# A change to a kernel

A Trainium2 kernel in Tile. Each change is traced through the code before it is run; then its result is given, and at the end why.

## The inputs

From the reference program:

~~~python
D_MODEL = 1024
BATCH = 1
SEQ = 512
DEPTH = 1
PLE_DIM = 256
ATTN_HEADS = 8
ATTN_KV_HEADS = 2
ATTN_HEAD_DIM = 64
ATTN_GROUPS = ATTN_HEADS // ATTN_KV_HEADS
WINDOW = 128
ATTN_BLOCK = 128
ROPE_THETA = 10000.0
DN_HEADS = 4
DN_HEAD_DIM = 128
DN_CONV = 4
DN_CHUNK = 64
D_FF = 4 * D_MODEL
EPS = 1e-6
ATTN_Q = ATTN_HEADS * ATTN_HEAD_DIM
ATTN_KV = ATTN_KV_HEADS * ATTN_HEAD_DIM
DN_W = DN_HEADS * DN_HEAD_DIM
MIX_WIDTH = ATTN_Q + DN_W
SPLIT_SIZES = (ATTN_Q, ATTN_KV, ATTN_KV, DN_W, DN_W, DN_W, DN_W, DN_HEADS, DN_HEADS)
D_IN = sum(SPLIT_SIZES)
CONV_CH = 3 * DN_W
RET_HEADS = 4
RET_DK = 128
RET_DV = 256
RET_CHUNK = 128
DIFF_HEADS = 4
DIFF_DK = 128
DIFF_DV = 256
Q_BLOCK = 128
N_GROUPS = 4
EXPERTS_PER_GROUP = 8
N_EXPERTS = 32
TOP_K = 2
D_EXPERT = 512
MOE_BLOCK = 128
RET_QK = 512
RET_V = 1024
DIFF_QK = 1024
DIFF_V = 1024
IN_OFFSETS = (512, 1024, 2048, 3072, 4096, 5120, 6144, 7168)
D_IN_2 = 8192
_drawn_inputs = setup_inputs
def setup_inputs(seed=0):
    out = dict(first_inputs(seed))
    for name, value in second_inputs(seed + 1).items():
        if name != "x":
            out[name + "_2"] = value
    return out
def setup_inputs(seed=0):
    import zlib
    import numpy as np
    out = dict(_drawn_inputs(seed))
    spreads = {}
    factors = {'sinks': 4.029,
     'norm_ple': 12.241,
     'lam_k2_2': 2.759,
     'diff_norm_2': 3.633,
     'b_router_expert_2': 3.697,
     'norm_final_2': 8.466,
     'b_router_group_2': 3.398}
    for name, (base, spread) in spreads.items():
        noise = np.random.default_rng([zlib.crc32(name.encode()), seed]).standard_normal(out[name].shape)
        drawn = base * np.exp(spread * noise) if base else spread * noise
        out[name] = __import__('jax').numpy.asarray(drawn.astype(out[name].dtype))
    for name, factor in factors.items():
        out[name] = (out[name] * factor).astype(out[name].dtype)
    return out
~~~

## The kernel

This version passes the check below. Parts that the changes do not touch are left out, as marked.

~~~python
from contextlib import ExitStack
import numpy as np
import concourse.bass as bass
import concourse.tile as tile
from concourse import mybir
from concourse._compat import with_exitstack
F32 = mybir.dt.float32
F32R = mybir.dt.float32r
I32 = mybir.dt.int32
AF = mybir.ActivationFunctionType
ALU = mybir.AluOpType
AX = mybir.AxisListType
PSUM = bass.MemoryType.PSUM
P = 128
S = 512
NT = S // P
D = 1024
KT = D // P
# ... lines 19 to 25 stand in the diff
WARM = (12, 14, 5)
THEN = 0
SILU = 1
ORDER = (0, 1, 2, 3, 4, 5)
STEPS = (0, 1, 2, 3, 4, 5, "r01", 6, 7, "s0", "s1", "r23", "s2", "s3")
BYPOOL = (0, 2)
# ... lines 32 to 52 stand in the diff
        if runs and k == runs[-1][0] + runs[-1][2] and m[k] == runs[-1][1] + runs[-1][2]:
            runs[-1][2] += 1
        else:
            runs.append([k, m[k], 1])
# ... lines 57 to 68 left out
_CONSTS1 = [("madd", 128), ("lev", 7 * 128), ("utri", 128), ("sel_last", 128), ("mask_s", 256)]
_CONSTSR = [("cos1", 512)]
_CONSTSS = [("sin1", 512)]
# ... lines 72 to 78 stand in the diff
        off[k] = (n, w)
        n += w
    return off, n
_GROUPS = {"c0": _CONSTS0, "c1": _CONSTS1, "cr": _CONSTSR, "cs": _CONSTSS, "c3": _CONSTS3, "c4": _CONSTS4, "c5": _CONSTS5, "c2": _CONSTS2}
_COFF = {g: _offsets(spec) for g, spec in _GROUPS.items()}
_CGRP = {k: g for g, spec in _GROUPS.items() for k, _ in spec}
def _const_tables():
    f32 = np.float32
    p = np.arange(P)[:, None]
    x = np.arange(P)[None, :]
    t = {}
    t["ident"] = (p == x).astype(f32)
    t["madd"] = np.where(p <= x, 0.0, NEG).astype(f32)
    lev = []
    for i in range(7):
        s = 1 << i
        lev.append(((x // (2 * s) == p // (2 * s)) & ((x // s) % 2 == 1) & ((p // s) % 2 == 0)).astype(f32))
    t["lev"] = np.concatenate(lev, 1)
    t["utri"] = (p <= x).astype(f32)
    t["sel_last"] = np.broadcast_to((p == P - 1), (P, P)).astype(f32)
    half = 32
    inv = (f32(1.0) / (f32(10000.0) ** (np.arange(half, dtype=f32) * f32(2.0 / 64)))).astype(f32)
    ang = (np.arange(S, dtype=f32)[None, :] * inv[np.arange(P) % half][:, None]).astype(f32)
    sgn = np.where((np.arange(P) % 64) < half, -1.0, 1.0)[:, None]
    t["cos1"] = np.cos(ang.astype(np.float64)).astype(f32)
    t["sin1"] = (np.sin(ang.astype(np.float64)) * sgn).astype(f32)
    xw = np.arange(256)[None, :]
    t["mask_s"] = np.where((xw > p) & (xw <= p + P), 0.0, NEG).astype(f32)
    xd = np.arange(512)[None, :]
    t["mask_d"] = np.where(xd <= 384 + p, 0.0, NEG).astype(f32)
    gamma = (1.0 - np.exp2(-5.0 - np.arange(4))).astype(f32).astype(np.float64)
    rel = (xd - p).astype(np.float64)
    t["ret"] = np.concatenate(
        [np.where(rel >= 0, np.exp(np.log(g) * np.maximum(rel, 0.0)), 0.0) * (128.0 ** -0.5) for g in gamma],
        1).astype(f32)
    inv2 = (f32(10000.0) ** (-np.arange(0, 128, 2, dtype=f32) / f32(128))).astype(f32)
# ... lines 115 to 122 stand in the diff
    u["iota_g"] = np.broadcast_to(np.arange(4, dtype=f32)[None] - f32(NE // 8), (P, 4))
    u["iota_s"] = np.broadcast_to(np.arange(P, dtype=f32)[None], (P, P))
# ... lines 125 to 134 stand in the diff
    k, n = w.shape
    return np.ascontiguousarray(w.reshape(k // P, P, n // P, P).transpose(1, 2, 0, 3)).reshape(P, -1)
def _col(v):
    return v.reshape(-1, P).T
def _bc(v):
    v = np.asarray(v).reshape(1, -1)
    return np.broadcast_to(v, (P, v.shape[1]))
def _pack(I):
    A = {}
    I = {k: np.asarray(v) for k, v in I.items()}
    A["xT"] = np.ascontiguousarray(I["x"][0].T.reshape(KT, P, S).transpose(1, 0, 2)).reshape(P, -1)
    A["pT"] = np.ascontiguousarray(I["p"][0, 0].T.reshape(2, P, S).transpose(1, 0, 2)).reshape(P, -1)
    w = I["w_in"][0]
    aq, ak, av, dq, dk, dv, dz, db, da = np.split(w, np.cumsum([512, 128, 128, 512, 512, 512, 512, 4, 4])[:-1], axis=1)
    order = [0, 4, 1, 5, 2, 6, 3, 7]
    aq = aq.reshape(D, 8, 64)[:, order].reshape(D, 512)
    dba = np.concatenate([db, da, np.zeros((D, 120), w.dtype)], 1)
    A["w_in"] = _wt(np.concatenate([dba, av, dk, dq, dv, ak, aq, dz], 1))
    wo = I["w_o"][0]
    wo = np.concatenate([wo[:512].reshape(8, 64, D)[order].reshape(512, D), wo[512:]], 0)
    A["w_o"] = np.concatenate([_wt(wo[:512]), _wt(wo[512:])], 1)
# ... lines 156 to 166 left out
    parts = []
# ... lines 168 to 226 left out
    for _ in main:
        i += 1
        for _ in range(n * i // steps - n * (i - 1) // steps):
            next(fill, None)
    for _ in fill:
        pass
class K:
# ... lines 234 to 238 left out
        self.ps = ctx.enter_context(tc.tile_pool(name="ps", bufs=4, space=PSUM))
        self.right = ctx.enter_context(ExitStack())
        self.wp = self.right.enter_context(self.pool("wp", "right"))
        self.hp = self.right.enter_context(self.pool("hp", "right"))
    def pool(self, name, side=None):
        return self.tc.tile_pool(name=name, bufs=1, side=side, reuse_waits="tile")
    def acc(self, name="acc"):
        return self.ps.tile([P, 512], F32, name=name, tag="acc", bufs=3)
    def pt(self, name="pt"):
        return self.ps.tile([P, 512], F32, name=name, tag="pt", bufs=5)
# ... lines 249 to 251 left out
    def c(self, name, a=0, b=None):
        g = _CGRP[name]
        o, w = _COFF[g][0][name]
        return self.ct[g][:, o + a:o + (w if b is None else b)]
# ... lines 256 to 258 left out
    def split(self, hi, lo, src, scale=None):
# ... lines 260 to 268 left out
    def wload(self, name, i):
        raw = self.wp.tile([P, 1024], F32, name="wraw", bufs=2)
# ... lines 271 to 273 left out
        hi = self.wp.tile([P, 1024], F32R, name="whi", bufs=3)
        lo = self.wp.tile([P, 1024], F32R, name="wlo", bufs=3)
# ... lines 276 to 279 left out
    def mm3(self, ps, w, uh, ul, off=0, start=True, stop=True):
# ... lines 281 to 283 left out
        for k in range(n):
            ws = slice(off + k * P, off + (k + 1) * P)
# ... lines 286 to 288 left out
    def led(self, w, uh, ul, at, fin, ps=None):
        ps = self.acc() if ps is None else ps
# ... lines 291 to 297 left out
    def rsqrt(self, pool, src, m, scale, name):
# ... lines 299 to 307 left out
        for _ in range(3):
            nc.vector.scalar_tensor_tensor(t, o, -0.5, o, op0=ALU.mult, op1=ALU.mult)
            nc.vector.tensor_mul(t, t, ms)
            last = nc.vector.scalar_tensor_tensor(o, t, 1.5, o, op0=ALU.add, op1=ALU.mult)
# ... lines 312 to 316 left out
    def rowbc(self, ps, col, n=NT):
# ... lines 318 to 323 left out
        ps = self.pt("keep")
        for _ in range(n):
            self.nc.tensor.matmul(ps[:, :P], self.ones, self.c("ident"), start=True, stop=True)
    def transposes(self, ps, srcs, ident=None):
# ... lines 328 to 331 left out
        self.ws = {0: self.wload("w_in", 0)}
# ... lines 333 to 335 left out
        self.ws[10] = self.wload("w_in", 10)
# ... lines 337 to 370 left out
    def wide(self, name):
        return self.r8.tile([P, 2048], F32, name=name, tag="r8", bufs=8)
    def norm_begin(self, gname, ap, nb=6, between=None, both=False):
# ... lines 374 to 397 left out
        def finish():
# ... lines 399 to 404 left out
            last = nc.scalar.activation(rb, pb, AF.Copy)
# ... lines 406 to 408 left out
    def mixer1(self):
        nc, tc, T = self.nc, self.tc, self.T
        with ExitStack() as es:
# ... lines 412 to 417 left out
            ws = {0: self.wsplit(self.ws[0])}
# ... lines 419 to 443 left out
            G = self.gates(ap, gb)
# ... lines 445 to 524 left out
            held = []
            for n in range(KT):
# ... lines 527 to 531 left out
                if n < NPART:
                    part = [avT, *aq][n]
# ... lines 534 to 585 left out
        be = ap.tile([P, 16], F32, name="begc")
# ... lines 587 to 606 left out
    def delta(self, ap, kT, qT, vb, G, oT):
        nc = self.nc
        H = 4
# ... lines 610 to 617 left out
        def each(ps, f):
            for h in range(H):
                a, b = f(h)
                last = nc.tensor.matmul(ps[:, h * P:(h + 1) * P], a, b, start=True, stop=True)
            return last.ins
        def prep(c):
            sl = slice(c * P, (c + 1) * P)
            col = lambda n: G[n][:, c * 4:(c + 1) * 4]
# ... lines 626 to 653 left out
            nc.vector.tensor_mul(kb, r4(pk2), bch(col("be")))
# ... lines 655 to 736 left out
    def delta_out(self, ap, oT, z, dh, dl, tmp):
        nc = self.nc
        H = 4
# ... lines 740 to 747 left out
    def sliding(self, ap, akT, aqT, avT, tmp):
# ... lines 749 to 754 left out
        col = lambda n: ap.tile([P, 4], F32, name=n, bufs=2)
# ... lines 756 to 799 left out
    def mlp(self, pp):
        nc, tc, T = self.nc, self.tc, self.T
        with ExitStack() as es:
# ... lines 803 to 811 left out
            def ada_(j):
                raw = ap.tile([P, 2 * D], F32, name="adaw", bufs=2)
# ... lines 814 to 819 left out
            for c in range(4):
                ah, al = [], []
                def up(ps):
                    t = ap.tile([P, S], F32, name="relu", tag="tmp", bufs=6)
                    last = nc.vector.scalar_tensor_tensor(t, ps, 0.0, rb, op0=ALU.max, op1=ALU.mult)
                    rooted[:] = [getattr(last, "ins", last)]
                    nc.scalar.activation(t, t, AF.Square)
                    h = ap.tile([P, S], F32R, name="ah", tag="act", bufs=20)
                    l = ap.tile([P, S], F32R, name="al", tag="act", bufs=20)
                    self.split(h, l, t)
                    ah.append(h)
                    al.append(l)
# ... lines 832 to 853 left out
                for n in range(KT):
                    ps = self.acc()
                    self.mm3(ps, self.wtile("w_down", c * KT + n), ah, al)
                    last = nc.vector.tensor_add(self.hT[n], self.hT[n], ps)
# ... lines 858 to 864 left out
    def ple(self):
        nc, tc, T = self.nc, self.tc, self.T
        with ExitStack() as es:
            ap = es.enter_context(self.pool("ple"))
            ph, pl = [[t[:, k * S:(k + 1) * S] for k in range(2)] for t in self.p2]
# ... lines 870 to 915 left out
            parts = [(st, self.ones[:, :1], slice(i, i + 1)) for i, st in enumerate((s1, s2))]
# ... lines 917 to 945 left out
            for k in range(KT):
# ... lines 947 to 952 left out
                last = nc.vector.scalar_tensor_tensor(ul[k], t, sh1[:, k:k + 1], uh[k].bitcast(F32), op0=ALU.add,
# ... lines 954 to 962 left out
    def rope_tables(self, ap):
        nc = self.nc
        if True:
# ... lines 966 to 974 left out
            rest = 2.0 * np.pi
            for _ in range(6):
                m, e = np.frexp(rest)
                part = float(np.ldexp(np.round(m * 256.0), int(e) - 8))
# ... lines 979 to 987 left out
    def mixer2(self):
        nc, tc, T = self.nc, self.tc, self.T
        uh, ul = self.u2
        H = 4
        scale = float(128.0 ** -0.5)
        with ExitStack() as es:
# ... lines 994 to 998 left out
            col = lambda n, m=4: ap.tile([P, m], F32, name=n, bufs=2)
# ... lines 1000 to 1015 left out
            def values(v):
                ws = [self.wtile("w_in2", pos[0] + i) for i in range(2)]
                pos[0] += 2
                for b in range(2):
                    ps = self.acc()
                    for j in range(2):
                        tok = slice((2 * b + j) * P, (2 * b + j + 1) * P)
# ... lines 1023 to 1079 left out
            def diff(q, k, v, oh, ol):
                aT = ap.tile([P, NT, S], F32, name="aT", tag="aT", bufs=1)
                held = {}
# ... lines 1083 to 1085 left out
                    s = [ap.tile([P, S], F32, name="ds", tag="ds", bufs=4) for _ in range(2)]
# ... lines 1087 to 1101 left out
                def turn(n):
                    nk = (n + 1) * P
                    s = held.pop(n)
                    pp = self.pt("pdt")
                    self.transposes(pp, [s[:, kt * P:(kt + 1) * P] for kt in range(n + 1)])
                    nc.scalar.activation(aT[:, 0:n + 1, n * P:(n + 1) * P],
                                         pp[:, :nk].rearrange("p (k q) -> p k q", q=P), AF.Copy)
# ... lines 1109 to 1180 left out
            dead = [ap.tile([P, S], F32, name="mo", tag=g, bufs=4) for g in ("ds", "oc") for _ in range(4)]
            dead += cut(ap.tile([P, NT, S], F32, name="mo", tag="aT", bufs=1).rearrange("p t s -> p (t s)"))
            for _ in range(2):
                dead += cut(ap.tile([P, NT, 256], F32, name="mo", tag="v", bufs=2).rearrange("p t d -> p (t d)"), 2)
# ... lines 1185 to 1189 left out
            for n in range(KT):
# ... lines 1191 to 1196 left out
                nc.vector.scalar_tensor_tensor(self.hT[n], ps, g1[:, n:n + 1], self.hT[n], op0=ALU.mult, op1=ALU.add)
            for k in range(KT):
                self.dbg(f"x1_{k}", self.hT[k])
    def moe(self):
        nc, tc, T = self.nc, self.tc, self.T
        with ExitStack() as es:
            mo = self.mo = es.enter_context(self.pool("mo"))
            with ExitStack() as sc:
                rp = sc.enter_context(self.pool("route", "right"))
                self.scraps = [[t, 0] for t in (self.cs, self.sn)]
                self.scraps += [[self.wp.tile([P, 1024], F32, name="scrap", tag=g, bufs=n), 0]
# ... lines 1208 to 1213 left out
                self.rows()
                self.x1_rows(1)
                with ExitStack() as self.late:
                    self.tables(rp, self.route(rp))
# ... lines 1218 to 1229 stand in the diff
                    nc.scalar.activation(self.g2[:, b * 512:(b + 1) * 512], pg, AF.Copy)
                    h = slice(b * HALF, (b + 1) * HALF)
                    nc.vector.tensor_copy(self.g2h[h], self.g2[h, b * 512:(b + 1) * 512])
                self.experts()
    def eload(self, src):
        raw = self.wide("eraw") if self.nraw % (8 + NMORE) < 8 else self.spare()
        self.nraw += 1
        last = self.nc.sync.dma_start(raw, src)
        self.loaded = getattr(last, "ins", last)
        return raw
    def spare(self):
        return self.extra.tile([P, 2048], F32, name="spare", bufs=NMORE)
    def scrap(self, ap, shape, name, dt=F32):
        m = int(np.prod(shape))
        for x in self.scraps:
            if x[1] + m <= x[0].shape[1]:
                t = x[0][:, x[1]:x[1] + m]
                x[1] += m
                if len(shape) > 1:
                    names = [f"x{i}" for i in range(len(shape))]
                    t = t.rearrange(f"p ({' '.join(names)}) -> p {' '.join(names)}",
                                    **dict(zip(names[1:], shape[1:])))
# ... lines 1252 to 1257 left out
    def u_slot(self, name):
        return self.hp.tile([P, S], F32, name=name, tag="u", bufs=16)
    def router_begin(self):
        nc = self.nc
        sh2 = self.mod[:, 3 * KT:4 * KT]
# ... lines 1263 to 1271 left out
        self.sh2 = sh2
# ... lines 1273 to 1295 left out
        ps = self.pt("ps_ss")
# ... lines 1297 to 1305 left out
    def route(self, ap):
        nc = self.nc
        V = nc.vector
# ... lines 1309 to 1312 left out
        b3 = lambda x, m: x.unsqueeze(2).to_broadcast([P, x.shape[1], m])
        gl = self.lg[:, :, 0:4]
        gm, gs, ge = t(NT), t(NT), t(NT, 4)
        V.tensor_reduce(gm, gl, axis=AX.X, op=ALU.max)
        eq, gi = t(NT, 4), t(NT)
        io = self.c("iota_g").unsqueeze(1).to_broadcast([P, NT, 4])
        V.tensor_tensor(eq, gl, b3(gm, 4), op=ALU.is_equal)
        V.tensor_mul(eq, eq, io)
        V.tensor_reduce(gi, eq, axis=AX.X, op=ALU.min)
        V.tensor_tensor(eq, eq, b3(gi, 4), op=ALU.is_equal)
# ... lines 1323 to 1336 left out
        V.tensor_tensor(oh, ioe, ea, op=ALU.is_equal)
        V.tensor_tensor(lt, ioe, ea, op=ALU.is_gt)
# ... lines 1339 to 1352 left out
        with self.tc.issue_after(ends.ins):
            self.keep(WARM[0])
        pm = t(NT, 2, NE)
        V.tensor_mul(pm, oh4, pr[:, :NT * NE].rearrange("p (t e) -> p t e", t=NT).unsqueeze(2)
                     .to_broadcast([P, NT, 2, NE]))
        V.tensor_reduce(lt[:, :, 0], pm.rearrange("p t k e -> p (t k) e"), axis=AX.X, op=ALU.add)
        dest = ap.tile([P, 2 * NT], I32, name="dest")
        V.tensor_copy(dest, lt[:, :, 0])
        ab = ap.tile([P, 2, 2 * NT], I32, name="ab")
# ... lines 1362 to 1369 stand in the diff
        V.tensor_tensor(ob, self.c("iota_e", 0, 8).unsqueeze(1).to_broadcast([P, 2 * NT, 8]), b3(ab[:, 0, :], 8),
# ... lines 1371 to 1381 stand in the diff
        last = V.tensor_copy(self.slot, pt[:, 0:8])
        self.late.enter_context(self.tc.issue_after(getattr(last, "ins", last)))
# ... lines 1384 to 1386 left out
        def weigh():
            gt = gs
            V.tensor_sub(ge, gl, b3(gm, 4))
# ... lines 1390 to 1394 left out
            last = nc.scalar.activation(w[:, :, 1:2], w[:, :, 1:2], AF.Exp)
            if SILU:
                with self.tc.issue_after(last.ins):
                    nc.scalar.activation(self.mo.tile([P, 1], F32, name="warm2"), self.ones[:, 0:1], AF.Silu)
            V.tensor_scalar_add(w[:, :, 0:1], w[:, :, 1:2], 1.0)
            V.reciprocal(w[:, :, 0:1], w[:, :, 0:1])
            V.tensor_mul(w[:, :, 0:1], w[:, :, 0:1], gt.unsqueeze(2))
            V.tensor_mul(w[:, :, 1:2], w[:, :, 1:2], w[:, :, 0:1])
            sw = self.mo.tile([P, 8, 2], I32, name="sw")
            wk, wr, ow = self.wk, t(2 * NT), self.ow
# ... lines 1405 to 1408 left out
                    V.tensor_sub(wr, wr if k else wf, wk[:, k, :].bitcast(F32))
            V.tensor_mul(ow, ob.unsqueeze(2).to_broadcast([P, 2 * NT, 3, 8]),
# ... lines 1411 to 1417 stand in the diff
            nc.sync.dma_start(self.tab.rearrange("(b p) c -> p b c", p=P), sw)
        return weigh
    def rows(self):
        nc = self.nc
        for t in range(NT):
            row = self.wp.tile([P, D], F32, name="h2row", tag="whi" if t % 2 else "wlo", bufs=3)
            for b in range(2):
                pp = self.acc("ph2")
                half = row[:, b * 512:(b + 1) * 512]
                self.transposes(pp, [self.xg[4 * b + k][:, t * P:(t + 1) * P] for k in range(4)])
                nc.scalar.activation(half, pp, AF.Identity, scale=self.r_ffn[:, t:t + 1])
            self.dbg(f"hr_{t}", row)
            nc.sync.dma_start(self.h2d[t * P:(t + 1) * P, :], row)
    def x1_rows(self, b):
        nc = self.nc
        for t in range(NT):
            pp = self.acc("px1")
            self.transposes(pp, [self.hT[4 * b + k][:, t * P:(t + 1) * P] for k in range(4)])
            x = self.u_slot("x1row")
            nc.scalar.activation(x, pp, AF.Copy)
            self.rowed = nc.sync.dma_start(self.x1d[t * P:(t + 1) * P, b * 512:(b + 1) * 512], x).ins
    def tables(self, ap, then):
        nc = self.nc
        V = nc.vector
        n = [0]
        def t(*shape, dt=F32):
            n[0] += 1
            return self.scrap(ap, shape, f"tb{n[0]}", dt)
        io = self.c("iota_e")
        cn = t(NE)
        V.tensor_sub(cn, self.se[:, NE:2 * NE], self.se[:, 0:NE])
        if not THEN:
            then()
# ... lines 1451 to 1457 stand in the diff
                V.scalar_tensor_tensor(key, key, top[:, i + 7:i + 8], key, op0=ALU.is_lt, op1=ALU.mult)
        ti = t(NE, dt=I32)
# ... lines 1460 to 1466 stand in the diff
        pm = t(NE)
        sp, cp = t(NE), t(NE)
        V.tensor_scalar(pm, en, ip, None, op0=ALU.is_equal)
        po = self.pt("porder")
        for i in range(2):
            last = nc.tensor.matmul(po[:, i * NE:(i + 1) * NE], self.se[0:NE, 64 + i:65 + i].to_broadcast([NE, P]), pm[0:NE],
                                    start=True, stop=True)
        if THEN:
            with self.tc.issue_after(last.ins):
                then()
        if WARM[2]:
            with self.tc.issue_after(last.ins):
# ... lines 1479 to 1481 left out
        win, left, off = t(NBLK, NE), t(NBLK, NE), t(NBLK, NE)
        b4 = lambda x: x.unsqueeze(1).to_broadcast([P, NBLK, NE])
        woff, wrow = [self.c(n).rearrange("p (b e) -> p b e", b=NBLK) for n in ("woff", "wrow")]
        V.tensor_sub(left, b4(cp), woff)
        V.tensor_tensor(off, left, wrow, op=ALU.is_le)
        V.tensor_add(win, b4(sp), woff)
        V.tensor_scalar(win, win, 2.0 * S, None, op0=ALU.min)
        V.scalar_tensor_tensor(off, off, BIG, wrow, op0=ALU.mult, op1=ALU.add)
        self.ix = self.mo.tile([P, NBLK * NE], I32, name="ix")
        V.tensor_add(self.ix.rearrange("p (b e) -> p b e", b=NBLK), win, off)
        self.iota_s = self.w_rt[:, :P]
# ... lines 1493 to 1512 stand in the diff
        nc.gpsimd.memset(t, int(BIG))
        nc.gpsimd.indirect_dma_start(
            out=t, out_offset=None, in_=self.tab[:, :], in_offset=bass.IndirectOffsetOnAxis(ap=ix, axis=0),
            bounds_check=2 * S - 1, oob_is_err=False)
# ... lines 1517 to 1528 stand in the diff
        r = slice(i % 2 * HALF, (i % 2 + 1) * HALF)
# ... lines 1530 to 1540 stand in the diff
                bounds_check=S - 1, oob_is_err=False)
            for h in range(2):
                k = slice(4 * h, 4 * h + 4)
                pp = self.pt("pxs")
# ... lines 1545 to 1593 stand in the diff
        m, r = (HALF, slice(HALF, P)) if few else (P, slice(0, P))
        pa = self.pt("paT")
        for k in range(4):
            nc.tensor.transpose(pa[:, k * P:k * P + m], s[:, k * P:(k + 1) * P], self.c("ident")[r, r])
# ... lines 1598 to 1621 stand in the diff
                    nc.vector.tensor_mul(y, ps[0], self.g2h)
                else:
                    for b in range(2):
                        cs = slice(b * 512, (b + 1) * 512)
                        nc.vector.tensor_mul(y[:, cs], ps[b], self.g2[:, cs])
            if stay:
                return y
            self.scatter(few, y, ix)
    def scatter(self, few, y, ix):
        self.nscat += 1
# ... lines 1632 to 1640 stand in the diff
                                   skip_runtime_bounds_check_because=why)
    def weights(self, e, c):
        return self.T["w_exp"][bass.ds(e, 1), :, c, :].rearrange("a p x -> p (a x)")
# ... lines 1644 to 1650 stand in the diff
            return self.weights(number[j], c)
        order = [(0, c) for c in range(4)] + [(1, c) for c in range(4)]
# ... lines 1653 to 1656 left out
        at = {u: i for i, u in enumerate(order)}
        pos = len(self.raws)
        assert list(self.raws) == order[:pos]
        def fetch(n):
            nonlocal pos
            while pos < min(n, len(order)):
                self.raws[order[pos]] = self.eload(source(*order[pos]))
                pos += 1
        def use(j, c):
            fetch(at[j, c] + 8 + NMORE)
            return self.raws.pop((j, c))
        return use, fetch
# ... lines 1669 to 1732 stand in the diff
                    i = step
                    if i not in parts:
                        parts[i] = self.pt("pl")
                        self.place(BIDE, rest[BIDE], parts[i], i)
                    self.place(NE - 1, rest[NE - 1], parts[i], i)
                    a = self.xf[i // 2][:, i % 2 * 512:(i % 2 + 1) * 512]
                    nc.vector.tensor_add(a, a, parts[i])
                    self.square(i)
                elif step[0] == "r":
                    self.roots([int(c) for c in step[1:]])
# ... lines 1743 to 1778 stand in the diff
            with (self.tc.issue_after(last) if last else ExitStack()):
                last = nc.sync.dma_start((xf, yf)[a][t], (self.x1d, self.yd)[a][t * P:(t + 1) * P, :])
                last = getattr(last, "ins", last)
        nc.sync.dma_start(self.nf[:, :D], self.T["rows"])
# ... lines 1783 to 1785 left out
        self.f = {n: self.post.tile([P, NT], F32, name="fin_" + n, bufs=1) for n in "qhwr"}
        self.f["s"] = [self.post.tile([P, NT], F32, name="fin_s", bufs=2) for _ in range(2)]
    def square(self, i):
        cs = slice(i % 2 * 512, (i % 2 + 1) * 512)
        self.nc.scalar.activation(self.nf[:, D:][:, cs], self.xf[i // 2][:, cs], AF.Square,
                                  accum_out=self.f["s"][i % 2][:, i // 2:i // 2 + 1])
    def roots(self, tiles):
# ... lines 1793 to 1795 left out
        for i in cols:
            nc.vector.tensor_scalar(q[:, i], self.f["s"][0][:, i], self.f["s"][1][:, i], 1.0 / D, op0=ALU.add, op1=ALU.mult)
        for i in cols:
            nc.vector.tensor_scalar(h[:, i], q[:, i], -0.5, -0.5 * EPS, op0=ALU.mult, op1=ALU.add)
# ... lines 1800 to 1802 left out
        for _ in range(3):
# ... lines 1804 to 1833 left out
~~~

## The check

Each version is built for the chip and then run in the instruction-level simulator with its race detector on. The run must end, and the outputs must be finite and agree with the reference within bounds. A version can fail by a data race, a semaphore race, a deadlock, NaN or inf, wrong values, a read of memory that it has not written, or a refusal by the build. The simulator fills memory that was never written with NaN and refuses most reads of bytes that still belong to an earlier tile. Tile gives a tile its slot at its first write; tiles of one tag take their slots in the order in which the code first writes them, while other ready work may be reordered; a deadlock over slots is found when the kernel is built. The race detector takes semaphore waits and drains, with what follows from them, as order. Queue order serves between TensorE's matmuls and transposes, except in the row-tile case below; on another engine it does not order a compute instruction's write after an earlier compute instruction's read, whatever the distance. It also counts as data races, when nothing orders them, two engines on one PSUM bank and 32-partition quadrant, reads included; two matmuls from different row tiles of one tiling mode into one bank and quadrant; and two Pool instructions in which different Q7 cores both read or both write the same 16 partitions, the cores being counted from each operand's start partition. A wait on an engine's compute instruction covers its earlier compute instructions. Most reads of SBUF or PSUM bytes last written under another tensor's name are refused, padding included.

## Change 1, to the kernel above

~~~diff
--- before.py
+++ after.py
@@ -19,7 +19,7 @@
 EPS = 1e-6
 NEG = -1e30
 NE = 32
-NMORE = 6
+NMORE = 8
 BIDE = NE - 2
 LEAD = (KT, 2, 1)
 HP = 60
@@ -32,21 +32,21 @@
 LOADS = [(1, 0), (1, 1), (0, 0), (0, 1), (1, 2), (0, 2), (1, 3), (0, 3)]
 XDVE = ()
 DE = 512
-AHEAD = 2
+AHEAD = 3
 NPART = 6
 NSCAN = 2
 KEEP = (1, 15, 8, 0)
-NBLK = S // P
+NBLK = 5
 BIG = 4096.0
+NX = (NBLK - 1) * NE
 HALF = P // 2
-WIDE = 7
-SECOND = (6, 11)
-_SMALL = iter(range(WIDE, NE - 2))
-RANK = {6: 0, 11: 1}
-RANK.update({j: j - 13 for j in range(15, 20)})
-RANK.update({j: next(_SMALL) for j in range(2, NE) if j not in RANK})
-FEW = [j >= 2 and RANK[j] >= WIDE for j in range(NE)]
-CAP = [HALF if FEW[j] else P for j in range(NE)]
+NFIX = 3
+PLAN = "HHHHHHHEHHHHHHHDHHHHHHHFHFHHHFHH"
+WIN = [{"H": (HALF,), "F": (P,), "E": (P, HALF), "D": (P, P)}[k] for k in PLAN]
+SECOND = [j for j in range(NE) if len(WIN[j]) > 1]
+_BY = sorted(range(NFIX, NE), key=lambda j: ("DEFH".index(PLAN[j]), j))
+RANK = {j: i for i, j in enumerate(_BY)}
+FEW = [WIN[j] == (HALF,) for j in range(NE)]
 def _runs(m):
     runs = []
     for k in sorted(m):
@@ -72,7 +72,7 @@
 _CONSTS3 = [("mask_d", 512), ("ret", 4 * 512)]
 _CONSTS4 = [("freq", 1), ("rsign", 1), ("side", 1)]
 _CONSTS2 = [("strict", 128), ("iota_g", 4), ("iota_s", 128), ("tok", 8)]
-_CONSTS5 = [("iota_x", 96), ("iota_e", 32), ("iota_f", 32), ("iota_p", 1), ("woff", 128), ("wrow", 128)]
+_CONSTS5 = [("iota_x", NX), ("iota_e", 32), ("iota_f", 32), ("iota_p", 1), ("woff", NBLK * NE), ("wrow", NBLK * NE)]
 def _offsets(spec):
     off, n = {}, 0
     for k, w in spec:
@@ -115,8 +115,8 @@
     t["freq"] = inv2[np.arange(P) % 64][:, None]
     t["rsign"] = np.where(np.arange(P) < 64, -1.0, 1.0).astype(f32)[:, None]
     u = t
-    u["iota_x"] = np.broadcast_to(1024.0 - np.arange(96, dtype=f32)[None], (P, 96)).copy()
-    u["iota_x"][:, list(SECOND)] = 0
+    u["iota_x"] = np.broadcast_to(1024.0 - np.arange(NX, dtype=f32)[None], (P, NX)).copy()
+    u["iota_x"][:, SECOND] = 0
     u["iota_e"] = np.broadcast_to(np.arange(NE, dtype=f32)[None], (P, NE))
     u["iota_f"] = u["iota_e"] - f32(NE)
     u["strict"] = (p < x).astype(f32)
@@ -125,10 +125,12 @@
     u["tok"] = (np.arange(P)[:, None] + P * (np.arange(8)[None] // 2)).astype(f32)
     u["iota_p"] = np.arange(P, dtype=f32)[:, None]
     u["side"] = (np.arange(P) >= HALF).astype(f32)[:, None]
-    few = np.array(FEW, f32)
-    u["woff"] = np.broadcast_to(np.concatenate([b * P - (b > 0) * HALF * few for b in range(NBLK)])[None], (P, NBLK * NE))
-    row = np.broadcast_to(np.arange(P, dtype=f32)[:, None], (P, NE))
-    u["wrow"] = np.concatenate([np.where(few > 0, row % HALF, row)] + [row] * (NBLK - 1), 1)
+    size = np.full((NBLK, NE), P, f32)
+    for j, w in enumerate(WIN):
+        size[:len(w), j] = w
+    u["woff"] = np.broadcast_to((np.cumsum(size, 0) - size).reshape(1, -1), (P, NBLK * NE))
+    row = np.arange(P, dtype=f32)[:, None]
+    u["wrow"] = np.where(size.reshape(1, -1) < P, row % HALF, row)
     return {g: np.ascontiguousarray(np.concatenate([t[k].reshape(P, -1) for k, _ in spec], 1), f32)
             for g, spec in _GROUPS.items()}
 def _wt(w):
@@ -1218,12 +1220,16 @@
             self.right.close()
             with ExitStack() as rs:
                 self.extra = rs.enter_context(self.pool("extra"))
+                self.rowp = rs.enter_context(self.pool("rowp", "right"))
                 self.post = rs.enter_context(self.pool("post", "right"))
+                self.xs = self.post.tile([P, KT, 9 * P], F32, name="xs")
                 self.g2 = self.post.tile([P, D], F32, name="g2row")
                 self.g2h = self.post.tile([P, 512], F32, name="g2half")
                 self.use, fetch = self.places()
-                fetch(8 + NMORE)
-                self.sorted_x()
+                rows = [self.spare() for _ in range(2)]
+                with self.tc.issue_after(self.rowed):
+                    fetch(8 + NMORE)
+                self.sorted_x(rows)
                 for b in range(2):
                     pg = self.pt("pg2")
                     self.rowbc(pg, self.mod[:, 5 * KT + 4 * b:5 * KT + 4 * b + 4], 4)
@@ -1362,8 +1368,9 @@
         V.tensor_scalar(ab[:, 0, :], dest, 7, None, op0=ALU.logical_shift_right)
         V.tensor_scalar(ab[:, 1, :], dest, 127, None, op0=ALU.bitwise_and)
         ob = t(2 * NT, 8)
-        hot, osr = [self.wp.tile([P, 1024], F32R, name="hot", tag=g, bufs=3) for g in ("whi", "wlo")]
-        osr = osr.rearrange("p (a m) -> p a m", a=2 * NT)
+        hot, *osr = [self.u_slot("hot").bitcast(F32R) for _ in range(3)]
+        four = osr
+        osr = [x.rearrange("p (a m) -> p a m", a=NT)[:, i] for x in osr for i in range(NT)]
         obr = hot[:, :64].rearrange("p (a m) -> p a m", a=2 * NT)
         self.ow = hot[:, 64:256].rearrange("p (a k m) -> p a k m", a=2 * NT, k=3)
         self.wk = hot[:, 256:280].rearrange("p (k a) -> p k a", k=3)
@@ -1371,11 +1378,11 @@
                         op=ALU.is_equal)
         V.tensor_mul(obr, ob, b3(self.c("tok"), 8))
         for a in range(0, 2 * NT, 4):
-            V.tensor_tensor(osr[:, a:a + 4], self.c("iota_s").unsqueeze(1).to_broadcast([P, 4, P]), b3(ab[:, 1, a:a + 4], P),
+            V.tensor_tensor(four[a // 4].rearrange("p (a m) -> p a m", a=4), self.c("iota_s").unsqueeze(1).to_broadcast([P, 4, P]), b3(ab[:, 1, a:a + 4], P),
                             op=ALU.is_equal)
         pt = self.pt("pslot")
         for a in range(2 * NT):
-            put = nc.tensor.matmul(pt[:, 0:8], osr[:, a, :], obr[:, a, :], start=(a == 0), stop=(a == 2 * NT - 1))
+            put = nc.tensor.matmul(pt[:, 0:8], osr[a], obr[:, a, :], start=(a == 0), stop=(a == 2 * NT - 1))
         with self.tc.issue_after(put.ins):
             self.keep(WARM[1])
         self.slot = self.mo.tile([P, 8], I32, name="slot")
@@ -1411,7 +1418,7 @@
                          wk.bitcast(F32).rearrange("p k a -> p a k").unsqueeze(3).to_broadcast([P, 2 * NT, 3, 8]))
             pw = self.pt("pwts")
             for a in range(2 * NT):
-                nc.tensor.matmul(pw[:, 0:24], osr[:, a, :], ow[:, a].rearrange("p k b -> p (k b)"), start=(a == 0),
+                nc.tensor.matmul(pw[:, 0:24], osr[a], ow[:, a].rearrange("p k b -> p (k b)"), start=(a == 0),
                                  stop=(a == 2 * NT - 1))
             V.tensor_copy(sw[:, :, 0], self.slot)
             V.tensor_reduce(sw[:, :, 1].bitcast(F32), pw[:, 0:24].rearrange("p (k b) -> p b k", k=3), axis=AX.X, op=ALU.add)
@@ -1451,7 +1458,7 @@
         key, top, m = t(NE), t(NE), t(NE)
         V.tensor_scalar(m, io, -1.0, float(NE), op0=ALU.mult, op1=ALU.add)
         V.scalar_tensor_tensor(key, cn, 2.0 * NE, m, op0=ALU.mult, op1=ALU.add)
-        V.memset(key[:, 0:2], -1.0)
+        V.memset(key[:, 0:NFIX], -1.0)
         for i in range(0, NE, 8):
             V.max(top[:, i:i + 8], key)
             if i + 8 < NE:
@@ -1460,7 +1467,7 @@
         V.tensor_copy(ti, top)
         V.tensor_scalar(ti, ti, 2 * NE - 1, None, op0=ALU.bitwise_and)
         en = t(NE)
-        V.tensor_copy(en[:, 0:2], io[:, 0:2])
+        V.tensor_copy(en[:, 0:NFIX], io[:, 0:NFIX])
         for p0, r0, n_ in _runs(RANK):
             V.tensor_scalar(en[:, p0:p0 + n_], ti[:, r0:r0 + n_], -1.0, float(NE), op0=ALU.mult, op1=ALU.add)
         ip = self.c("iota_p")
@@ -1493,20 +1500,22 @@
         nc.gpsimd.tensor_copy(self.iota_s, self.c("iota_s"))
         self.wtab = self.mo.tile([1, NBLK * NE], I32, name="wtab")
         self.etab = self.mo.tile([1, NBLK * NE], I32, name="etab")
-        self.xtab = self.mo.tile([1, 9], I32, name="xtab")
+        self.xtab = self.mo.tile([1, 17], I32, name="xtab")
         row = lambda x: x[0:1].rearrange("p b e -> p (b e)")
         V.tensor_copy(self.etab.rearrange("p (b e) -> p b e", b=NBLK), en[0:1].unsqueeze(1).to_broadcast([1, NBLK, NE]))
         V.tensor_copy(self.wtab, row(win))
-        self.fx = self.mo.tile([1, 96], F32, name="fx")
+        self.fx = self.mo.tile([1, NX], F32, name="fx")
         V.scalar_tensor_tensor(self.fx, row(left)[:, NE:], 0.0, self.c("iota_x")[0:1, :], op0=ALU.is_gt, op1=ALU.mult)
     def left_over(self):
         V = self.nc.vector
-        nx, vx = [self.mo.tile([1, n], F32, name=f"left{n}") for n in (1, 8)]
-        V.max(vx, self.fx)
-        V.tensor_scalar(self.xtab[:, 0:8], vx, -1.0, 1024.0, op0=ALU.mult, op1=ALU.add)
+        nx, vx = [self.mo.tile([1, n], F32, name=f"left{n}") for n in (1, 16)]
+        V.max(vx[:, 0:8], self.fx)
+        V.scalar_tensor_tensor(self.fx, self.fx, vx[:, 7:8], self.fx, op0=ALU.is_lt, op1=ALU.mult)
+        V.max(vx[:, 8:16], self.fx)
+        V.tensor_scalar(self.xtab[:, 0:16], vx, -1.0, 1024.0, op0=ALU.mult, op1=ALU.add)
         V.tensor_scalar(vx, vx, 0.0, None, op0=ALU.is_gt)
         V.tensor_reduce(nx, vx, axis=AX.X, op=ALU.add)
-        V.tensor_copy(self.xtab[:, 8:9], nx)
+        V.tensor_copy(self.xtab[:, 16:17], nx)
     def note(self, ix):
         nc = self.nc
         t = self.post.tile([P, 2], I32, name="note", bufs=NE + len(SECOND))
@@ -1517,12 +1526,11 @@
         return t
     def select(self, j):
         tok = self.tok[j]
-        self.sel[j] = self.post.tile([P, S], F32R, name="sel", bufs=2)
         for t in range(NT):
             self.nc.vector.tensor_scalar(self.sel[j][:, t * P:(t + 1) * P], self.iota_s, float(t * P), tok, op0=ALU.add,
                                          op1=ALU.is_equal)
-    def part(self, y):
-        t = self.post.tile([P, D], F32R, name="part", bufs=2)
+    def part(self, j, y):
+        t = self.parts[j]
         self.split(t[:, :512], t[:, 512:], y)
         return t[:, :512], t[:, 512:]
     def place(self, j, rows, ps, i):
@@ -1530,11 +1538,12 @@
         w = self.sel[j][r, i // 2 * P:(i // 2 + 1) * P]
         for k, x in enumerate(rows):
             self.nc.tensor.matmul(ps, w, x[r], start=(j == BIDE and k == 0), stop=(j == NE - 1 and k == 1))
-    def sorted_x(self):
-        nc = self.nc
-        self.xs = self.post.tile([P, KT, 9 * P], F32, name="xs")
-        for b in range(8):
-            row = self.post.tile([P, D], F32, name="row", tag=("ey", "part", "ex")[b % 3], bufs=2)
+    def sorted_x(self, more):
+        nc = self.nc
+        nc.vector.memset(self.xs[:, :, 2 * S:], 0.0)
+        rows = [self.rowp.tile([P, D], F32, name="row", tag=t, bufs=2) for t in ("ey", "ey", "ex", "ex")]
+        rows += [x[:, i * D:(i + 1) * D] for x in more for i in range(2)]
+        for b, row in enumerate(rows):
             last = nc.gpsimd.indirect_dma_start(
                 out=row, out_offset=None, in_=self.h2d[:, :],
                 in_offset=bass.IndirectOffsetOnAxis(ap=self.slot[:, b:b + 1], axis=0),
@@ -1545,49 +1554,48 @@
                 self.transposes(pp, [row[:, i * P:(i + 1) * P] for i in range(4 * h, 4 * h + 4)])
                 dst = self.xs[:, k, b * P:(b + 1) * P]
                 src = pp.rearrange("p (k s) -> p k s", k=4)
-                shift = self.sh2[:, k].unsqueeze(2).to_broadcast([P, 4, P])
-                if h and b:
-                    nc.scalar.activation(dst, src, AF.Copy)
-                    nc.gpsimd.tensor_add(dst, dst, shift)
+                if h:
+                    for i in range(4):
+                        nc.scalar.activation(dst[:, i], src[:, i], AF.Identity, bias=self.sh2[:, 4 + i:5 + i])
                 else:
-                    nc.vector.tensor_add(dst, src, shift)
+                    nc.vector.tensor_add(dst, src, self.sh2[:, k].unsqueeze(2).to_broadcast([P, 4, P]))
         self.gathered = last.ins
-        with self.tc.issue_after(last.ins):
-            nc.gpsimd.memset(self.xs[:, :, 2 * S:], 0.0)
     def window(self, col, m):
-        x = self.post.tile([P, KT, P], F32, name="ex", bufs=2)[:, :, :m]
+        x = self.rowp.tile([P, KT, P], F32, name="ex", bufs=2)[:, :, :m]
         self.nc.scalar.activation(x, self.xs[:, :, bass.ds(col, m)], AF.Copy)
         return x
     def halves(self, ps, lhs, rhs, start, stop):
         for i in range(2):
             self.nc.tensor.matmul(ps[i * HALF:(i + 1) * HALF], lhs, rhs[i], start=start, stop=stop)
-    def up_begin(self, j, few, xs):
-        if few:
+    def up_begin(self, xs):
+        out = []
+        for x in xs:
+            few = x.shape[-1] == HALF
             ps = self.acc("ph")
-            return [(ps, ps, x) for x in xs]
-        return [(self.acc("ph"), self.pt("pu"), x) for x in xs]
-    def up(self, few, pss, c, raw):
+            out.append((few, ps, ps if few else self.pt("pu"), x))
+        return out
+    def up(self, pss, c, raw):
         for q in range(2):
             k = 2 * c + q
             w = [raw[:, (2 * q + i) * 512:(2 * q + i + 1) * 512] for i in range(2)]
             st = dict(start=(k == 0), stop=(k == KT - 1))
-            for g, u, x in pss:
+            for few, g, u, x in pss:
                 if few:
                     self.halves(g, x[:, k, :], w, **st)
                 else:
                     for ps, y in ((g, w[0]), (u, w[1])):
                         self.nc.tensor.matmul(ps, x[:, k, :], y, **st)
-    def gated(self, few, pss, ws):
+    def gated(self, pss, ws):
         nc = self.nc
         out = []
         with self.tc.high_priority(offset=HP):
-            for (g, u, _), w in zip(pss, ws):
+            for (few, g, u, _), w in zip(pss, ws):
                 s = self.post.tile([P, 512], F32, name="es", bufs=3)
                 if few:
                     s, g, u, w = s[HALF:], g[:HALF], u[HALF:], w[HALF:]
                 nc.scalar.activation(s, g, AF.Silu)
                 nc.vector.scalar_tensor_tensor(s, s, w, u, op0=ALU.mult, op1=ALU.mult)
-                out.append(s)
+                out.append((few, s))
         return out
     def turn(self, few, s):
         nc = self.nc
@@ -1598,24 +1606,24 @@
         a = self.post.tile([P, 4, P], F32, name="ea", bufs=3)[:, :, :m]
         with self.tc.high_priority(offset=HP):
             nc.scalar.activation(a, pa.rearrange("p (k s) -> p k s", k=4)[:, :, :m], AF.Copy)
-        return a
-    def down(self, few, aa, use, ixs, stay=False):
-        nc = self.nc
-        pss = [[self.pt("py") for _ in range(1 if few else 2)] for _ in aa]
+        return few, a
+    def down(self, aa, use, ixs, stay=False):
+        nc = self.nc
+        pss = [[self.pt("py") for _ in range(1 if few else 2)] for few, _ in aa]
         for c in range(2):
             raw = use(4 + c)
             for q in range(2):
                 k = 2 * c + q
                 w = [raw[:, (2 * q + b) * 512:(2 * q + b + 1) * 512] for b in range(2)]
                 st = dict(start=(k == 0), stop=(k == 3))
-                for a, ps in zip(aa, pss):
+                for (few, a), ps in zip(aa, pss):
                     if few:
                         self.halves(ps[0], a[:, k, :], w, **st)
                     else:
                         for p, y in zip(ps, w):
                             nc.tensor.matmul(p, a[:, k, :], y, **st)
-        for ps, ix in zip(pss, ixs):
-            y = self.post.tile([P, D], F32, name="ey", bufs=2)
+        for (few, _), ps, ix in zip(aa, pss, ixs):
+            y = self.rowp.tile([P, D], F32, name="ey", bufs=2)
             with self.tc.high_priority(offset=HP):
                 if few:
                     y = y[:, :512]
@@ -1632,9 +1640,9 @@
         to = (self.x1d, self.yd)[self.nscat % 2]
         if few:
             to = to.rearrange("s (b x) -> (s b) x", b=2)
-        self.nc.gpsimd.indirect_dma_start(
+        self.scattered = self.nc.gpsimd.indirect_dma_start(
             out=to[:, :], out_offset=bass.IndirectOffsetOnAxis(ap=ix, axis=0), in_=y, in_offset=None,
-            bounds_check=(2 * S if few else S) - 1, oob_is_err=False, compute_op=ALU.add)
+            bounds_check=(2 * S if few else S) - 1, oob_is_err=False, compute_op=ALU.add).ins
     def load(self, ap, hi, *engines):
         why = "rows' places and experts' numbers, computed from one-hot counts that bound them"
         return self.nc.values_load(ap, engines=engines, min_val=0, max_val=hi,
@@ -1644,7 +1652,7 @@
     def places(self):
         number = {}
         def source(j, c):
-            if j < 2:
+            if j < NFIX:
                 return self.T["w_exp"][j, :, c, :]
             if j not in number:
                 number[j] = self.load(self.etab[0:1, j:j + 1], NE - 1, mybir.EngineType.SP)
@@ -1669,64 +1677,70 @@
     def experts(self):
         nc, tc, T = self.nc, self.tc, self.T
         ET = mybir.EngineType
-        notes, self.sel, self.tok, self.idx = {}, {}, {}, {}
-        windows = lambda j: [b * NE + j for b in range(2 if j in SECOND else 1)]
+        notes, self.tok, self.idx = {}, {}, {}
+        windows = lambda j: [(b * NE + j, m) for b, m in enumerate(WIN[j])]
         def look(j):
-            t = [self.note(self.ix[:, i:i + 1]) for i in windows(j)]
-            ws = [x[:, 1:2].bitcast(F32) for x in t]
-            ixs = [x[:, 0:1] for x in t]
-            if FEW[j]:
-                i2 = self.post.tile([P, 1], I32, name="note2", bufs=NE)
-                nc.vector.tensor_scalar(i2, ixs[0], 2.0, self.c("side"), op0=ALU.mult, op1=ALU.add)
-                if j >= BIDE:
-                    self.idx[j] = i2
-                    self.tok[j] = self.mo.tile([P, 1], F32, name=f"tok{j}")
-                    nc.vector.tensor_copy(self.tok[j], ixs[0])
-                ixs = [i2]
-            notes[j] = ws, ixs
+            notes[j] = [], []
+            for i, m in windows(j):
+                t = self.note(self.ix[:, i:i + 1])
+                ix = t[:, 0:1]
+                if m == HALF:
+                    i2 = self.post.tile([P, 1], I32, name="note2", bufs=NE)
+                    nc.vector.tensor_scalar(i2, ix, 2.0, self.c("side"), op0=ALU.mult, op1=ALU.add)
+                    if j >= BIDE:
+                        self.idx[j] = i2
+                        self.tok[j] = self.mo.tile([P, 1], F32, name=f"tok{j}")
+                        nc.vector.tensor_copy(self.tok[j], ix)
+                    ix = i2
+                notes[j][0].append(t[:, 1:2].bitcast(F32))
+                notes[j][1].append(ix)
         held = {}
         def turn(j):
-            held[j] = [self.turn(FEW[j], s) for s in held[j]]
+            held[j] = [self.turn(*s) for s in held[j]]
         def down(j):
-            r = self.down(FEW[j], held.pop(j), lambda c: self.use(j, c), notes.pop(j)[1], j >= BIDE)
+            r = self.down(held.pop(j), lambda c: self.use(j, c), notes.pop(j)[1], j >= BIDE)
             if j >= BIDE:
                 rest[j] = r
         rest = {}
-        with tc.issue_after(self.gathered):
+        behind = self.gathered
+        with tc.issue_after(behind):
             for j in range(AHEAD):
                 look(j)
         for j in range(NE):
             if j == 0:
-                xs = [self.xs[:, :, 0:P]]
+                xs = [self.xs[:, :, 0:HALF]]
             else:
-                xs = [self.window(self.load(self.wtab[0:1, i:i + 1], 2 * S, ET.Activation), CAP[j]) for i in windows(j)]
-            if j + AHEAD < NE:
-                look(j + AHEAD)
-            few = FEW[j]
-            pss = self.up_begin(j, few, xs)
+                xs = [self.window(self.load(self.wtab[0:1, i:i + 1], 2 * S, ET.Activation), m) for i, m in windows(j)]
+            pss = self.up_begin(xs)
             last = j - 1 if j - 1 in held else None
             for c in range(4):
                 if c == 2 and last is not None and j != 1:
                     turn(last)
                     down(last)
-                self.up(few, pss, c, self.use(j, c))
-            held[j] = self.gated(few, pss, notes[j][0])
+                    behind = self.scattered
+                self.up(pss, c, self.use(j, c))
+            held[j] = self.gated(pss, notes[j][0])
             if j == 1:
                 for i in range(2):
                     turn(i)
                     down(i)
+                behind = self.scattered
+            if j + AHEAD < NE:
+                with tc.issue_after(behind):
+                    look(j + AHEAD)
+        self.closing()
         for j in range(BIDE, NE):
             self.select(j)
         with tc.issue_after(self.loaded):
             self.gather()
-        rest[BIDE] = self.part(rest[BIDE])
+        rest[BIDE] = self.part(BIDE, rest[BIDE])
         turn(NE - 1)
         down(NE - 1)
         parts = {}
         for i in ORDER:
             parts[i] = self.acc("pl") if len(parts) < 3 else self.pt("pl")
             self.place(BIDE, rest[BIDE], parts[i], i)
-        rest[NE - 1] = self.part(rest[NE - 1])
+        rest[NE - 1] = self.part(NE - 1, rest[NE - 1])
         with tc.manual_schedule(engines={ET.DVE, ET.PE}):
             for step in STEPS:
                 if isinstance(step, int):
@@ -1743,36 +1757,41 @@
                 else:
                     self.scaled(int(step[1]))
         self.left_over()
-        n = nc.values_load(self.xtab[0:1, 8:9], min_val=0, max_val=8)
+        n = nc.values_load(self.xtab[0:1, 16:17], min_val=0, max_val=16)
         with tc.If(n > 0):
             for j in range(BIDE, NE):
                 hi, lo = rest[j]
-                y = self.post.tile([P, D], F32, name="ey", bufs=2)[:, :512]
+                y = self.rowp.tile([P, D], F32, name="ey", bufs=2)[:, :512]
                 nc.vector.tensor_add(y, hi.bitcast(F32), lo.bitcast(F32))
                 self.scatter(True, y, self.idx[j])
             with tc.For_i(0, n, 1) as v:
-                c = nc.values_load(self.xtab[0:1, bass.ds(v, 1)], min_val=0, max_val=95)
+                c = nc.values_load(self.xtab[0:1, bass.ds(v, 1)], min_val=0, max_val=NX - 1)
                 e = nc.values_load(self.etab[0:1, bass.ds(c, 1)], min_val=0, max_val=NE - 1)
                 col = nc.values_load(self.wtab[0:1, NE:][:, bass.ds(c, 1)], min_val=0, max_val=2 * S)
                 ii = self.post.tile([P, 1], I32, name="ii")
                 nc.vector.tensor_copy(ii, self.ix[:, NE:][:, bass.ds(c, 1)])
                 note = self.note(ii)
                 once = lambda c_: self.eload(self.weights(e, c_))
-                pss = self.up_begin(None, False, [self.window(col, P)])
+                pss = self.up_begin([self.window(col, P)])
                 for c_ in range(4):
-                    self.up(False, pss, c_, once(c_))
-                s = self.gated(False, pss, [note[:, 1:2].bitcast(F32)])
-                self.down(False, [self.turn(False, s[0])], once, [note[:, 0:1]])
+                    self.up(pss, c_, once(c_))
+                s = self.gated(pss, [note[:, 1:2].bitcast(F32)])
+                self.down([self.turn(*s[0])], once, [note[:, 0:1]])
             self.gather()
             for i in range(2 * NT):
                 self.square(i)
             self.roots(range(NT))
             for t in range(NT):
                 self.scaled(t)
+    def closing(self):
+        self.sel, self.parts = {}, {}
+        for j in range(BIDE, NE):
+            x = self.wide("closing")
+            self.sel[j], self.parts[j] = x[:, :S].bitcast(F32R), x[:, S:S + D].bitcast(F32R)
     def gather(self):
         nc = self.nc
         self.nf = self.wide("nfrow")
-        x = [self.spare() for _ in range(NT)]
+        x = [self.wide("rowf") for _ in range(NT)]
         xf, yf = [[x[i + t // 2][:, t % 2 * D:(t % 2 + 1) * D] for t in range(NT)] for i in (0, NT // 2)]
         last = None
         for a, t in LOADS:
~~~

### Trace

1. The diff, hunk by hunk.
- `NMORE` 6→8: `spare` slots in `extra`, `eload` cycle of 16, prefetch depth 16.
- `AHEAD` 3, `NBLK` 5, `NX` 128, `NFIX` 3, `PLAN`/`WIN` replace `RANK`, `FEW`, `CAP`.
- `iota_x` becomes 128 wide, `woff` and `wrow` 160 wide; both tables are rebuilt from `size`.
- `moe`: new pool `rowp`, `xs` declared first in `post`, two `spare` tiles as `rows`, fetch behind `rowed`.
- `route`: `hot` and `osr` move to three `u_slot` tiles, viewed as F32R.
- `tables`: three fixed experts, `xtab` 17 wide, `fx` 128 wide.
- `left_over`: two `max` passes, 16 entries.
- `select`, `part`: tiles come from `closing`.
- `sorted_x`: eight row buffers, memset on VectorE, bias through ScalarE.
- `window`, `up`, `gated`, `turn`, `down`: `few` per window; `ex`, `ey` in `rowp`.
- `scatter` records `scattered`; `experts` moves `look` to the end of the trip.
- `closing` is new; `gather` takes `wide` tiles.

2. `PLAN` has 32 letters: E at 7, D at 15, F at 23, 25, 29, H elsewhere. `SECOND` = [7, 15]. `_BY` gives rank 0 to position 15, rank 1 to 7, ranks 2 to 4 to 23, 25, 29, ranks 5 to 28 to the other H positions. `key[:, 0:3]` is -1, so 29 experts fill `top[0:29]`, which matches ranks 0 to 28. Positions 0, 30, 31 are H, as `xs[:, :, 0:HALF]` and `self.tok` need.

3. Do the windows cover every row? H position: sizes 64,128,128,128,128, `woff` 0,64,192,320,448, total 576. E: 128,64,128,128,128, `woff` 0,128,192,320,448. D and F: 640. An expert holds at most 512 rows. `wrow` is `row % 64` only where size is 64. Block 1 of positions 7 and 15 is zeroed in `iota_x`, index 7 and 15 of `left[NE:]`, and those are the windows the main loop runs. `win` is capped at 1024, and 1024+128 = 9·128 fits `xs`.

4. `left_over`. `fx` values 1024−i are distinct. With fewer than 8 positive, `vx[7]` = 0, `fx < 0` is false everywhere, `fx` becomes 0 and `vx[8:16]` = 0, so `n` counts only the first pass. With 8 or more, the top 8 are removed. Could more than 16 windows be left? 1024 rows over 32 experts average 32; 17 leftovers would need about 17 experts above 64 rows, over 1088 rows, or fewer larger ones with more rows still. Not reachable in practice. Unused `xtab` entries (1024) lie beyond `n`.

5. SBUF space, per partition. `r8` 8×8 = 64 KiB, `extra` 8×8 = 64 KiB (was 48), `rowp` `ey` 2×4 + `ex` 2×4 = 16, `xs` 8×1152×4 = 36, `g2` 4, `g2h` 2, `es` 6, `ea` 6, about 198 KiB. Before: `extra` 48, `post` with `sel` 4, `part` 8, `ey` 8, `ex` 8, `xs` 36, `g2`, `g2h`, `es`, `ea` 18. Net growth is 16 − 12 = 4 KiB, plus `note` 34 and `note2` 32 slots unchanged. Part of the constant groups and outer pools is in lines left out, so the total cannot be formed.

6. `spare` slots. Code order of first writes: `rows` are declared first, but `fetch(16)` writes first. If `self.nraw` counts 8 raws already loaded, `fetch(16)` loads entries up to 16 with `nraw % 16` = 8..15, which are 8 `spare` tiles, filling all 8 slots. The two `rows` tiles are then first written in `sorted_x`, the ninth and tenth writes of the tag. Can they get a slot? A slot frees only when a raw's matmuls in `up`/`down` finish; those need `xs`, window or direct. Expert 0 reads `xs[:, :, 0:64]`, written from row 0 (`ey`), but the transposes for rows 4 to 7 sit in the code before it; TensorE order is the scheduler's and ready work may be reordered. Expert 1 goes through `window`, whose `bass.ds(col, m)` read depends on all of `xs`, including blocks 4 to 7. `order` begins with (0,0..3), (1,0..3): entries 0 to 7.

7. How many raws were preloaded? `pos = len(self.raws)` and the early loads into `raws` stand in lines left out. The old code ran `fetch(14)` with 6 `spare` slots: 8 `wide` plus 6 `spare`, filling both tags exactly, whether the first 8 were preloaded or not, since `eload` assigns by `nraw % 14`. The new code does the same with 16: entries 0 to 7 `wide`, entries 8 to 15 `spare`, all 8 slots, assuming `nraw` equals the position in `order`.

8. Follow the cycle. Tiles of one tag are first written in code order, so entries 8 to 15 take the eight slots before `rows[0]`. Entries 8 to 15 are the raws after the eight up-chunks of experts 0 and 1: by use order in `experts` they are the down-chunks (0,4), (0,5), (1,4), (1,5), then (2,0..3). (0,4) and (0,5) are read by `down(0)`. Does `down(0)` need `xs` blocks 4 to 7? It needs `up` of expert 0 (`xs` block 0, static slice, `wide` raws), `gated` with note 0, `turn(0)`. Note 0 is issued under `issue_after(behind)` with `behind = self.gathered`, the last indirect gather, b = 7, whose target is `rows[1]`, second half. The note's memset and indirect DMA are on GpSimd, the same engine, so they carry an edge behind that gather. Chain: gather 7 needs a `spare` slot; a slot needs `down(0)`'s matmuls on (0,4); those need `turn(0)`, `gated` with `w` from note 0; note 0 needs gather 7. Every other `spare` raw belongs to expert 1 or 2, whose `window` needs all of `xs`, and whose down or later stages need notes too. Expert 2's up needs only `window`, which needs blocks 4 to 7, which need `rows`. No slot can free: a cycle.

9. Does declaring `rows` before `fetch` close it? No: the slot comes at the first write, and the first writes of `rows` are the gathers at b = 4 and b = 6, after the eight loads in code order. The old code took its rows from `ey`, `part`, `ex`, none held by weights.

10. Remaining places. `hot` in tag `u` (16 slots) shares with `xg` and `x1row`; the count is in lines left out. `dst[:, i]` with bias `sh2[:, 4+i]` matches k = 4..7. At j = 7, `up_begin` takes two `acc` and one `pt`; at j = 15 two of each, and `down` four `py` of five. `closing` takes two `wide` tiles and `gather` five more; by then `wide` raws 176 to 183 of 192 are consumed, so seven of eight slots suffice. `ey` rows use both slots, freed by their transposes.

11. Weighing. A 4 KiB growth near a full SBUF could bring a refusal for space, but the total cannot be formed. The `spare` cycle of step 8 follows from the printed `fetch(8 + NMORE)`, `bufs=NMORE` and the write order, and holds on every schedule; it depends only on `nraw` tracking the position in `order`. The forecast is a deadlock over slots found at build.

Verdict before the run: it deadlocks (chance of passing: 17 in 100).

### Result

The version deadlocked.

~~~text
DeadlockException: Deadlock detected!
Tile spare_10687 (needed by I-10784, InstDMACopy from kernel.py::1547) is waiting for a slot of tag 'spare' (without tag= or offset=, a tile's tag is its name) of pool 'extra' (bufs=8); all of that tag's slots are held by spare_10689, spare_10691, spare_10693, spare_10695, spare_10697, spare_10699, spare_10701, spare_10703.
Tile eraw_10937 (needed by I-10938, InstDMACopy from kernel.py::1243) is waiting for a slot of tag 'r8' of pool 'r8' (bufs=8); all of that tag's slots are held by eraw_10109, eraw_10152, eraw_10195, eraw_10238, eraw_10897, eraw_10903, eraw_10909, eraw_10931.
If the tiles on a line above must be live at the same time, raise bufs= for their tag or give some of them another tag.
  line 1849, in kernel: with tile.TileContext(nc, **TCKW) as tc:
~~~

## Trying a fix

Step 8 found this cycle: `spare_10687` is `rows[0]`, first written by gather b = 4, and `spare_10689` to `spare_10703` are entries 8 to 15 of `fetch(8 + NMORE)`. The early fetch must leave as many `spare` slots as `rows` needs.

~~~diff
--- before.py
+++ after.py
@@ -1229,5 +1229,5 @@
                 rows = [self.spare() for _ in range(2)]
                 with self.tc.issue_after(self.rowed):
-                    fetch(8 + NMORE)
+                    fetch(8 + NMORE - len(rows))
                 self.sorted_x(rows)
                 for b in range(2):
~~~

Six loads and two row tiles now fill the eight `spare` slots; `use(0, 0)` fetches entries 14 and 15 after the row gathers in code order, so their slots come free through transposes that need no weights. No space is added. The two late loads fall outside the edge behind `rowed`, which should cost no order that data needs. A second fault in the closing part, or in values, could have been hidden by the build error. Chance of passing: 70 in 100.

The patched version passed the check.

It was not run on a chip. The run confirms that leaving two `spare` slots to `rows` breaks the cycle, and that no second fault lay behind it for the check. The patch cures the fault for the check. It gives up having entries 14 and 15 loaded ahead of the row gathers in code order and behind `rowed`; from `use(0, 0)` on the depth of 16 is kept.

## Why change 1 failed

By the check's rule a tile takes its slot at its first write, in code order within a tag, so declaring `rows` before `fetch` reserved nothing. The earlier kernel filled `spare` too, but took its rows from `ey`, `part` and `ex`, tags that hold no weights. The cycle is made of the code order of first writes within `spare`, the waits for `spare` slots, data dependencies and the `issue_after` edge on note 0.

On a chip. The build stops while the instructions are being ordered, so no program exists and nothing reaches a chip.

The trace in hindsight. Step 8 decided it, with the slot count of step 7 and the closing in step 9. Step 8's naming of entries 8 to 15 as "(0,4), (0,5), (1,4), (1,5), then (2,0..3)" and step 7's assumption on `nraw` rested on left-out lines; the eight `spare` holders confirm the count, not the names.

Step 1 is false where it says that `RANK` and `FEW` are replaced: both are still defined, now from `PLAN` and `WIN`, and only `CAP` goes. Step 5's net growth of 4 KiB leaves out the wider tables, such as the 96 columns (384 bytes) that `_CONSTS5` gains; neither point bears on the deadlock. Step 7 is false where it puts `pos = len(self.raws)` among the left-out lines: that line is printed in `places`; the slot count does not change.

The space doubt of steps 5 and 11 is settled in practice: the patched version changes no allocation and passes. The doubt on tag `u` in step 10 is settled the same way.

To carry over. When a change borrows tiles from a tag that a prefetch also fills, count that tag's first writes in code order against `bufs`, and check whether the readers of the earlier tiles depend on the borrowed ones.
